# A change to a kernel

A Trainium2 kernel in raw Bass for eight cores. Each change is traced through the code before it is run; then its result is given, and at the end why.

## The inputs

From the reference program:

~~~python
D_MODEL = 1024
BATCH = 8
SEQ = 2048
DEPTH = 1
DEC_BATCH = 32
DEC_SEQ = 1
PAST_LEN = 16384
HEAD_DIM = 64
A_HEADS = 8
A_GROUPS = ((128, 1), (512, 4), (2048, 16))
A_WIDTH = A_HEADS * HEAD_DIM
B_HEADS = D_MODEL // HEAD_DIM
B_WIDTH = B_HEADS * HEAD_DIM
DECAY_LORA = 64
AAA_LORA = 64
GATE_LORA = 160
D_FF = -(-8 * D_MODEL // (3 * 256)) * 256
ROPE_THETA = 10000.0
NORM_EPS = 1e-6
GN_EPS = 64e-5
STREAM_BLOCK = 128
A_COLS = len(A_GROUPS) * 3 * A_WIDTH
SHIFT_COLS = 3 * B_WIDTH + DECAY_LORA + AAA_LORA + GATE_LORA
IN_COLS = A_COLS + SHIFT_COLS + 2 * D_MODEL
def setup_inputs(seed: int = 0) -> dict:
    key = jax.random.key(seed)
    ks = jax.random.split(key, 32)
    nrm = jax.random.normal
    buf_lens = [min(w, PAST_LEN) for (w, _) in A_GROUPS]
    return {
        'x_prompt': nrm(ks[0], (BATCH, SEQ, D_MODEL), jnp.float32),
        'x_sample': nrm(ks[1], (DEC_BATCH, DEC_SEQ, D_MODEL), jnp.float32),
        'cache_kv_g1': nrm(ks[2], (DEPTH, DEC_BATCH, buf_lens[0], 2, A_HEADS, HEAD_DIM), jnp.float32),
        'cache_kv_g2': nrm(ks[3], (DEPTH, DEC_BATCH, buf_lens[1], 2, A_HEADS, HEAD_DIM), jnp.float32),
        'cache_kv_g3': nrm(ks[4], (DEPTH, DEC_BATCH, buf_lens[2], 2, A_HEADS, HEAD_DIM), jnp.float32),
        'state_shift': nrm(ks[5], (DEPTH, DEC_BATCH, SHIFT_COLS), jnp.float32),
        'state_wkv': 0.3 * nrm(ks[6], (DEPTH, DEC_BATCH, B_HEADS, HEAD_DIM, HEAD_DIM), jnp.float32),
        'norm_mix': 1.0 + 0.05 * nrm(ks[7], (DEPTH, D_MODEL), jnp.float32),
        'w_in': nrm(ks[8], (DEPTH, D_MODEL, IN_COLS), jnp.float32) * D_MODEL ** -0.5,
        'mu_shift': jax.random.uniform(ks[9], (DEPTH, SHIFT_COLS), jnp.float32),
        'w0': -1.0 + 0.5 * nrm(ks[10], (DEPTH, B_WIDTH), jnp.float32),
        'w2': 0.5 * nrm(ks[11], (DEPTH, DECAY_LORA, B_WIDTH), jnp.float32) * DECAY_LORA ** -0.5,
        'a0': 0.1 * nrm(ks[12], (DEPTH, B_WIDTH), jnp.float32),
        'a2': 0.5 * nrm(ks[13], (DEPTH, AAA_LORA, B_WIDTH), jnp.float32) * AAA_LORA ** -0.5,
        'g2': nrm(ks[14], (DEPTH, GATE_LORA, B_WIDTH), jnp.float32) * GATE_LORA ** -0.5,
        'k_k': 0.85 + 0.05 * nrm(ks[15], (DEPTH, B_WIDTH), jnp.float32),
        'k_a': 1.0 + 0.05 * nrm(ks[16], (DEPTH, B_WIDTH), jnp.float32),
        'r_k': 0.1 * nrm(ks[17], (DEPTH, B_HEADS, HEAD_DIM), jnp.float32),
        'gn_w': 1.0 + 0.05 * nrm(ks[18], (DEPTH, B_WIDTH), jnp.float32),
        'gn_b': 0.02 * nrm(ks[19], (DEPTH, B_WIDTH), jnp.float32),
        'w_proj_a': nrm(ks[20], (DEPTH, A_WIDTH, D_MODEL), jnp.float32) * A_WIDTH ** -0.5,
        'w_proj_b': nrm(ks[21], (DEPTH, B_WIDTH, D_MODEL), jnp.float32) * B_WIDTH ** -0.5,
        'w_out': nrm(ks[22], (DEPTH, D_MODEL, D_MODEL), jnp.float32) * D_MODEL ** -0.5,
        'norm_ffn': 1.0 + 0.05 * nrm(ks[23], (DEPTH, D_MODEL), jnp.float32),
        'w_gate': nrm(ks[24], (DEPTH, D_MODEL, D_FF), jnp.float32) * D_MODEL ** -0.5,
        'w_up': nrm(ks[25], (DEPTH, D_MODEL, D_FF), jnp.float32) * D_MODEL ** -0.5,
        'w_down': nrm(ks[26], (DEPTH, D_FF, D_MODEL), jnp.float32) * D_FF ** -0.5,
        'norm_final': 1.0 + 0.05 * nrm(ks[27], (D_MODEL,), jnp.float32),
    }
~~~

## The kernel

This version passes the check below. Parts that the changes do not touch are left out, as marked.

~~~python
import numpy as np
from contextlib import ExitStack
import concourse.bass as bass
import concourse.mybir as mybir
from concourse.bass_utils import run_bass_kernel_spmd
F32 = mybir.dt.float32
BF16 = mybir.dt.bfloat16
ALU = mybir.AluOpType
AF = mybir.ActivationFunctionType
AX = mybir.AxisListType
D = 1024
T = 2048
NB = 16
NS = 4
A_COLS = 4608
SH = 3360
# ... lines 17 to 48 left out
    ss_, tt_ = np.arange(128)[:, None], np.arange(128)[None, :]
# ... lines 50 to 59 left out
        self.sem, self.n, self.new, self.at = sem, 0, {}, at
    def by(self, *key):
        self.n += 1
        self.new[key] = self.n
        return self.sem, 1
    def to(self, *key):
        return self.sem, self.at[key] if self.at else 1
def build(tables):
# ... lines 68 to 81 left out
    w_pa_d = din("w_proj_a", [512, D])
    w_pb_d = din("w_proj_b", [D, D])
# ... lines 84 to 119 left out
    w_in_v = w_in_d.rearrange("(kc p) c -> p kc c", p=128)
    counts = {}
    with ExitStack() as st:
        def sem(name):
            return st.enter_context(nc.semaphore(name))
# ... lines 125 to 128 left out
        def sb(stack, name, shape, dt):
            uid[0] += 1
            return stack.enter_context(nc.sbuf_tensor(f"t{uid[0]}_{name}", list(shape), dt))
        ps = st.enter_context(nc.psum_tensor("ps", [128, 4096], F32))
        pb = [ps[:, i * 512:(i + 1) * 512] for i in range(8)]
        pbh = [t_.bitcast(BF16) for t_ in pb]
        ident = sb(st, "ident", [128, 128], F32)
# ... lines 136 to 149 left out
            n.ss = sb(ph, tag + "ss", [128, 4 * (NB + 1)], F32)
# ... lines 151 to 320 left out
        def B_sync(s):
            s.dma_start(out=hT_d, in_=hT[:]).then_inc(d_spill, 16)
            for t in range(NQ + 5):
# ... lines 324 to 374 left out
                for b in ((2 * NB, t) if t == 2 * NB + 1 else (t,) if 2 * NB + 1 < t < NQ else ()):
                    if b >= 2 * NB + 3:
                        s.wait_ge(*BV.to("oq", b - 3))
                    tok = blk(b)[2]
# ... lines 379 to 537 left out
        def B_exp_act(a, b, u):
# ... lines 539 to 542 left out
            for hh in range(4):
                h = 4 * u + hh
                ins = a.activation(out=Pq[u][:, hh, c0:256], in_=pb[4 + 2 * u + hh % 2][:, hh // 2 * 256 + c0:hh // 2 * 256 + 256], func=AF.Exp, scale=0.125,
                                   bias=nm[b % 2][:, h:h + 1], accum_out=nr[b % 3][:, 0, 512 + h:513 + h])
# ... lines 547 to 597 left out
        def B_pool(p):
# ... lines 599 to 601 left out
            for t in range(NQ + 4):
# ... lines 603 to 620 left out
                if t == 2 * NB:
# ... lines 622 to 625 left out
                    for q in range(3):
                        src = A_COLS + q * 1024
# ... lines 628 to 787 left out
        NU, LAG_P, LAG_C, LAG_O = 32, 4, 5, 9
        DP, DV, DA, DG = count("DP"), count("DV"), count("DA"), count("DG")
        d_dc, d_dc2, d_dcp = sem("d_rwkv_const"), sem("d_rwkv_const2"), sem("d_rwkv_const_cast")
        d_hc, d_ob, d_wkvp = [sem(f"d_hchunk{i}") for i in range(2)], [sem(f"d_ob_out{i}") for i in range(2)], sem("d_wkvp_out")
# ... lines 792 to 796 left out
        cols8 = sb(dx, "cols8", [128, 5, 8], F32)
        gnc = sb(dx, "gnc", [128, 2, 8], F32)
        hw0, ha0, c2ka, hrk = [sb(dx, n_, [128, 8], F32) for n_ in ("hw0", "ha0", "c2ka", "hrk")]
# ... lines 800 to 802 left out
        bo2 = sb(dx, "bo2", [128, 2], F32)
        cen = sb(dx, "cen", [128, 128], F32)
# ... lines 805 to 809 left out
        with ExitStack() as ph2:
            AR = [sb(ph2, f"AR{i}", [128, 4, 2, 512], BF16) for i in range(3)]
            Bf = [sb(ph2, f"Bf{i}", [128, 4, 512], BF16) for i in range(2)]
            Kf = [sb(ph2, f"Kf{i}", [128, 4, 512], BF16) for i in range(2)]
            G1 = [sb(ph2, f"G1{i}", [128, 8, 2, 64], BF16) for i in range(2)]
# ... lines 815 to 818 left out
            rr, kq, kk, kk2, dec, al, kf = [sb(ph2, n_, [128, 512], F32) for n_ in ("rr", "kq", "kk", "kk2", "dec", "al", "kf")]
# ... lines 820 to 826 left out
            G2 = [sb(ph2, f"G2{i}", [128, 8, 2, 64], BF16) for i in range(2)]
            BK = [sb(ph2, f"BK{i}", [128, 2, 8, 64], BF16) for i in range(2)]
            Vt2 = [sb(ph2, f"Vt2{i}", [128, 8, 64], BF16) for i in range(2)]
# ... lines 830 to 833 left out
            Uu = [sb(ph2, f"Uu{i}", [128, 4, 64], BF16) for i in range(2)]
            Mst = sb(ph2, "Mst", [128, 4, 64], F32)
            Mtm = sb(ph2, "Mtm", [128, 4, 64], F32)
            M0 = [sb(ph2, f"M0{i}", [128, 4, 64], BF16) for i in range(4)]
            ysb = sb(ph2, "ysb", [128, 512], F32)
            yc = [sb(ph2, f"yc{i}", [128, 4, 512], F32) for i in range(2)]
            var = sb(ph2, "var", [128, 4, 8], F32)
            rstd = [sb(ph2, f"rstd{i}", [128, 4, 8], F32) for i in range(2)]
            bv = sb(ph2, "bv", [128, 512], F32)
            so = sb(ph2, "so", [128, 512], F32)
            ob = [Wr[:, 14592:15104], sb(ph2, "ob1", [128, 512], BF16)[:]]
        E0, E1, C0_, C1, C2 = 0, 1, 5, 6, 7
# ... lines 846 to 860 left out
        for e_ in range(NU):
            for lt_, _ in tiles_of(e_):
                first_tile[e_, lt_] = len(first_tile)
        order = list(first_tile)
        def D_pool(p):
            for dst, src in ((bonesb[:], bones_d), (eye2, i64x2_d), (maskG[:], maskG_d), (maskL[:], maskL_d)):
# ... lines 867 to 872 stand in the diff
                if i >= 2:
                    p.wait_ge(*DV.to("mix", *order[i - 2]))
                if n:
                    p.wait_ge(*DG.to("save", e - 4, lt))
# ... lines 877 to 882 stand in the diff
                if lt == 8 + a_:
                    cg = e // 4
                    b4 = "p (b t) -> p b t"
                    p.wait_ge(*DA.to("gam", e))
                    p.wait_ge(*DV.to("mix", e, 4 + a_))
                    p.tensor_tensor(out=AR[cg % 3][:, a_, 1, :].rearrange(b4, b=4), in0=rr[:].rearrange(b4, b=4), in1=gam[:, :, 1:129], op=ALU.mult).then_inc(*DG.by("R", e))
                    p.wait_ge(*DA.to("ginv", e))
                    p.wait_ge(*DV.to("k2", e))
                    p.tensor_tensor(out=Kf[cg % 2][:, a_, :], in0=kf[:], in1=dec[:], op=ALU.mult).then_inc(*DG.by("KT", e))
                if hh == 0 and n == 3 and lt == 8 + a_:
                    p.wait_ge(*DP.to("proj", e, lt))
                    for q in range(3):
                        src = A_COLS + q * 1024 + 512 + a_ * 128
                        p.dma_start(out=Ws[:, :, q * 512 + a_ * 128:q * 512 + (a_ + 1) * 128], in_=w_in_v[:, :, src:src + 128]).then_inc(d_ws[a_], 16)
            p.wait_ge(*DP.to("proj", NU - 1, 11))
# ... lines 898 to 909 stand in the diff
            p.wait_ge(d_dcp, 64)
        def D_sync(s):
            s.dma_start(out=hc[0][:], in_=hT_d[:, :, 0:512]).then_inc(d_hc[0], 16)
            for dst, src in ((mu_c[:], mu_c_d), (cols8[:], cols8_d), (w2a2[:], w2a2_d), (bo2[:], bo2_d)):
                s.dma_start(out=dst, in_=src).then_inc(d_dc, 16)
            for dst, src in ((cen[:], cen_d), (gnc[:], gnc_d), (g2a[:], g2_d[0:128, :]), (g2b[:], g2_d[128:160, :])):
                s.dma_start(out=dst, in_=src).then_inc(d_dc2, 16)
            for t in range(NU + LAG_O):
                hh, n, a_, cg = unit(t)
                if t % 4 == 0 and cg < 7:
                    if t:
                        s.wait_ge(*DP.to("proj", t - 1, 11))
                    k = (cg + 1) % 4
                    s.dma_start(out=hc[(cg + 1) % 2][:], in_=hT_d[:, :, k * 512:(k + 1) * 512]).then_inc(d_hc[(cg + 1) % 2], 16)
                if t < 16 and a_ == 0:
                    s.wait_ge(*DA.to("lw", t))
                    s.dma_start(out=lw_d[n], in_=lw[:]).then_inc(d_lwout, 16)
                if 16 <= t < NU and a_ == 1:
                    s.wait_ge(*DP.to("gate", 4 * (cg - 3) + 3))
# ... lines 929 to 937 stand in the diff
                    oh, on, oa, _ = unit(o)
                    s.wait_ge(*DV.to("ob", o))
                    s.dma_start(out=obT_d[:, 4 * oh + oa, on * 512:(on + 1) * 512], in_=ob[o % 2]).then_inc(d_ob[o % 2], 16)
                if t < 16 and a_ == 2:
                    s.wait_ge(*DV.to("xh", t))
                    s.dma_start(out=xg_d[n, 0:128, :], in_=xg[cg % 3][:]).then_inc(d_xgout, 16)
                    s.dma_start(out=xg_d[n, 128:160, :], in_=xh[cg % 3][:]).then_inc(d_xgout, 16)
                if 15 <= t < NU - 1 and a_ == 3:
                    s.wait_ge(*DP.to("al", t))
                    s.wait_ge(d_lwout, 64)
                    s.dma_start(out=lw[:], in_=lw_d[(t - 15) // 4]).then_inc(d_lwin, 16)
            s.wait_ge(d_ob[0], 16 * 16)
            s.wait_ge(d_ob[1], 16 * 16)
            s.wait_ge(d_wkvp, 32)
        def D_tensor(pe):
            def mm(out, lhsT, rhs, start=True, stop=True):
                return pe.matmul(out, lhsT=lhsT, rhs=rhs, start=start, stop=stop, skip_group_check=True)
            def hv(hp):
                return slice(hp * 64, (hp + 1) * 64)
            def proj(e, lt, bk):
                cg = e // 4
# ... lines 959 to 961 left out
            def grams(p, src, key):
                cg, q = p // 4, p % 4
                for j in range(2):
                    tok = slice(q * 128 + j * 64, q * 128 + j * 64 + 64)
# ... lines 966 to 969 left out
            def step(p, k):
                for g in range(8):
                    for hp in range(2):
                        lo = slice(0 if k < 5 else 1, 1 if k == 1 else 2)
                        ins = mm(S01[hv(hp), g, lo, :], Lt[hv(hp), g, :], NW[hv(hp), g, lo, :] if k > 1 else G1[p % 2][hv(hp), g, lo, :])
                ins.then_inc(*DP.by("NW", p, k))
                if k < 6:
                    for g in range(8):
                        for hp in range(2):
                            ins = mm(S2[hv(hp), g * 64:(g + 1) * 64], NW[hv(hp), g, 0, :] if k > 1 else G1[p % 2][hv(hp), g, 0, :], Lt[hv(hp), g, :])
                    ins.then_inc(*DP.by("L", p, k))
            def rhs_rows(c, j):
                cg, q, b_ = c // 4, c % 4, c % 2
                if j == 0:
                    pe.wait_ge(*DV.to("W", c, 5))
                tok = slice(q * 128 + j * 64, q * 128 + j * 64 + 64)
# ... lines 986 to 998 left out
            def solve_rows(c, j):
                pe.wait_ge(*DA.to("R", c, j))
                for a_ in range(4):
                    for hp in range(2):
                        ins = mm(pb[C0_][hv(hp), 256 + a_ * 64:256 + (a_ + 1) * 64], Wf[c % 2][hv(hp), j * 4 + a_, :], Rh[hv(hp), a_, :])
                ins.then_inc(*DP.by("U", c, j))
            def state(c, j):
                b_ = c % 2
                for a_ in range(4):
                    for hp in range(2):
                        mm(pb[C1][hv(hp), a_ * 64:(a_ + 1) * 64], BK[b_][hv(hp), 1, j * 4 + a_, :], Vt2[b_][hv(hp), j * 4 + a_, :], j == 0 and a_ == 0, False)
                pe.wait_ge(*DA.to("U", c, j))
                for a_ in range(4):
                    for hp in range(2):
                        ins = mm(pb[C1][hv(hp), a_ * 64:(a_ + 1) * 64], BK[b_][hv(hp), 0, j * 4 + a_, :], Uu[j][hv(hp), a_, :], False, a_ == 3)
# ... lines 1014 to 1028 stand in the diff
            for t in range(NU + LAG_O):
                e, p, c, o = t, t - LAG_P, t - LAG_C, t - LAG_O
                if t == LAG_C:
                    pe.wait_ge(d_dc2, 64)
                isE, isP, isC, isO = e < NU, 0 <= p < NU, 0 <= c < NU, o >= 0
                hh, n, a_, cg = unit(e)
                oh, on, oa, og = unit(o)
                if isE:
                    if a_ == 0:
                        pe.wait_ge(d_hc[cg % 2], 16 * (cg // 2 + 1))
                    if n == 0:
                        if hh == 0 and a_ == 0:
                            pe.wait_ge(d_ws[4], 64)
                        elif hh:
                            pe.wait_ge(d_ws[a_], 48)
                    if n == 3:
# ... lines 1045 to 1051 stand in the diff
                        ins.then_inc(*DP.by("praw", e))
                    if a_ == 0 and hh == 0:
                        if e:
                            pe.wait_ge(*DV.to("A", e - 1))
                        proj(e, 12, E1)
                    if a_ == 2 and hh == 0:
                        pe.wait_ge(*DV.to("A", e - 1))
                        proj(e, 13, E1)
                        pe.wait_ge(*(DA.to("Vt2", p - 1) if p >= 1 else DA.to("al", e - 1)))
                        proj(e, 14, E0)
                        pe.wait_ge(*DV.to("mix", e, 14))
                    elif e:
                        pe.wait_ge(*(DA.to("Vt2", p - 1) if p >= 1 else DA.to("al", e - 1)))
                    proj(e, a_, E0)
                if isP:
                    if p % 4 == 0:
                        pe.wait_ge(*DV.to("A", p + 3))
                        pe.wait_ge(*DG.to("KT", p + 3))
                    if p:
                        pe.wait_ge(*DV.to("W", p - 1, 5))
                    grams(p, Bf, "G1")
                if isC:
                    if c:
                        pe.wait_ge(*DA.to("U", c - 1, 1))
# ... lines 1076 to 1082 stand in the diff
                        pe.wait_ge(*DV.to("ob", o - 1))
                    mm(pb[C2][:, :], bonesb[:], rk[og % 3][:, oa, :]).then_inc(*DP.by("bonus", o))
                if isE:
                    if a_ == 0 and hh == 0:
                        pe.wait_ge(*DV.to("mix", e, 12))
                    elif a_ == 2 and hh == 0:
                        pe.wait_ge(*DV.to("mix", e, 13))
# ... lines 1090 to 1092 left out
                if isC:
                    solve_rows(c, 0)
                if isP:
                    if p:
                        pe.wait_ge(*DA.to("L", p - 1, 5))
                    cp, q = p // 4, p % 4
                    for j in range(2):
                        tok = slice(q * 128 + j * 64, q * 128 + j * 64 + 64)
                        for ap in range(4):
                            for hp in range(2):
                                ins = mm(S2[hv(hp), (j * 4 + ap) * 64:(j * 4 + ap + 1) * 64], AR[cp % 3][hv(hp), ap, 0, tok], Bf[cp % 2][hv(hp), ap, tok])
                    ins.then_inc(*DP.by("L0", p))
                if isE:
                    pe.wait_ge(*DV.to("mix", e, a_))
# ... lines 1107 to 1113 stand in the diff
                if isP:
                    pe.wait_ge(*DV.to("G1", p))
# ... lines 1116 to 1126 stand in the diff
                        pe.wait_ge(d_lwin, 16 * (n + 1))
                    else:
                        pe.wait_ge(*DA.to("lw", e - a_))
                    ac = slice((4 * hh + a_) * 128, (4 * hh + a_ + 1) * 128)
                    mm(pb[E1][:, :], w2a2[0:64, ac], lw[0:64, :]).then_inc(*DP.by("dec", e))
                if isC:
                    rhs_rows(c, 1)
                if isP:
                    pe.wait_ge(*DV.to("G2", p))
                    pe.wait_ge(*DV.to("L0", p))
                    step(p, 1)
# ... lines 1138 to 1142 left out
                if isP:
# ... lines 1144 to 1148 left out
                    for s_, src in enumerate((Bf, Kf)):
                        for j in range(2):
                            tok = slice(q * 128 + j * 64, q * 128 + j * 64 + 64)
# ... lines 1152 to 1158 left out
                if isC:
                    state(c, 1)
                if isP:
                    if isE:
                        pe.wait_ge(*DA.to("al", e))
                    else:
                        pe.wait_ge(*DA.to("Vt2", p - 1))
                    vtt = pbh[E0].rearrange("p (g t) -> p g t", g=16)
                    for j in range(2):
                        tok = slice(q * 128 + j * 64, q * 128 + j * 64 + 64)
                        for ap in range(4):
# ... lines 1170 to 1175 stand in the diff
                        pe.wait_ge(d_xgin, 32 * (on + 1))
# ... lines 1177 to 1193 stand in the diff
                        pe.wait_ge(*DA.to("BK", p))
                    else:
                        pe.wait_ge(*DA.to("dec", e))
                    for b_ in range(4):
                        for hp in range(2):
# ... lines 1199 to 1237 stand in the diff
                isE, isP, isC = e < NU, 0 <= p < NU, 0 <= c < NU
                hh, n, a_, cg = unit(e)
                def shifted(lt):
                    i = first_tile[e, lt]
                    ct, bk = gct(hh, lt), dict(tiles_of(e))[lt]
                    a.wait_ge(*DP.to("proj", e, lt))
                    if i >= 2:
                        a.wait_ge(*DV.to("mix", *order[i - 2]))
                        a.wait_ge(*DG.to("save", *order[i - 2]))
                    a.activation(out=tmix[i % 2][0:wide(lt), 1:513], in_=pb[bk][0:wide(lt), :], func=AF.Identity, scale=mu_c[0:wide(lt), ct:ct + 1]).then_inc(*DA.by("tmix", e, lt))
                if isE:
# ... lines 1249 to 1269 left out
                if isC:
                    a.wait_ge(*DP.to("R", c, 0))
                    a.copy(out=Rh[:].rearrange("p a i -> p (a i)"), in_=pb[C0_][:, 0:256]).then_inc(*DA.by("R", c, 0))
                if isE:
                    shifted(4 + a_)
                if isC:
                    a.wait_ge(*DP.to("U", c, 0))
                    a.copy(out=Uu[0][:].rearrange("p a i -> p (a i)"), in_=pb[C0_][:, 256:512]).then_inc(*DA.by("U", c, 0))
                if isE:
                    shifted(8 + a_)
                    a.wait_ge(*DV.to("mix", e, 4 + a_))
                    if e:
# ... lines 1282 to 1287 stand in the diff
                        a.wait_ge(*DG.to("KT", e - 1))
                    a.activation(out=dec[:], in_=pb[E1][:, :], func=AF.Tanh, scale=0.5, bias=hw0[:, 4 * hh + a_:4 * hh + a_ + 1]).then_inc(*DA.by("dec", e))
                if isC:
                    a.wait_ge(*DP.to("R", c, 1))
                    a.copy(out=Rh[:].rearrange("p a i -> p (a i)"), in_=pb[C0_][:, 0:256]).then_inc(*DA.by("R", c, 1))
                if isP:
                    evac_NL(a, p, 1)
                if isE:
                    a.wait_ge(*DP.to("al", e))
# ... lines 1297 to 1302 stand in the diff
                if isP:
                    a.wait_ge(*DP.to("BK", p))
                    a.copy(out=BK[p % 2][:].rearrange("p s g t -> p (s g t)"), in_=pbh[E1]).then_inc(*DA.by("BK", p))
                if isE:
                    a.wait_ge(*DV.to("cs", e, 3))
                    d4 = dec[:].rearrange("p (b t) -> p b t", b=4)
                    a.activation(out=gam[:, :, 1:129], in_=d4, func=AF.Exp, scale=-C0D / 2).then_inc(*DA.by("gam", e))
                    a.activation(out=gC[cg % 3][:, a_, :], in_=d4[:, :, 127], func=AF.Exp, scale=-C0D / 2).then_inc(*DA.by("gC", e))
                if isP:
                    evac_NL(a, p, 2)
                    a.wait_ge(*DP.to("Vt2", p))
                    a.copy(out=Vt2[p % 2][:].rearrange("p g t -> p (g t)"), in_=pbh[E0][:, 0:512]).then_inc(*DA.by("Vt2", p))
                if isE:
                    a.wait_ge(*DA.to("gC", e))
                    a.activation(out=dec[:], in_=dec[:], func=AF.Exp, scale=C0D / 2, bias=cst[:, 0:1]).then_inc(*DA.by("ginv", e))
# ... lines 1318 to 1337 stand in the diff
        def evac_NL(a, p, k):
            if k < 5:
                a.wait_ge(*DP.to("L", p, k))
                a.copy(out=NW[:, :, 0, :], in_=S01[:, :, 0, :]).then_inc(*DA.by("N", p, k))
            else:
                a.wait_ge(*DP.to("L", p, k))
            a.copy(out=Lt[:].rearrange("p g t -> p (g t)"), in_=S2[:, :]).then_inc(*DA.by("L", p, k))
        def D_vector(v):
            def tt_(out, in0, in1, op=ALU.mult):
                return v.tensor_tensor(out=out, in0=in0, in1=in1, op=op)
            def settled(*key):
                v.wait_ge(*DV.to(*key))
# ... lines 1350 to 1357 left out
                v.tensor_scalar(out=dst, in0=src, scalar1=s1, scalar2=s2, op0=ALU.mult, op1=ALU.add).then_inc(*DV.by("col"))
# ... lines 1359 to 1364 left out
            for t in range(NU + LAG_O):
                e, p, c, o = t, t - LAG_P, t - LAG_C, t - LAG_O
                isE, isP, isC, isO = e < NU, 0 <= p < NU, 0 <= c < NU, o >= 0
                hh, n, a_, cg = unit(e)
                oh, on, oa, og = unit(o)
                if o == 0:
                    v.wait_ge(d_dc2, 64)
                def col(i):
                    return cols8[:, i, 4 * hh + a_:4 * hh + a_ + 1]
                def mix(lt, dst):
                    i = first_tile[e, lt]
                    w_, ct, bk = wide(lt), gct(hh, lt), dict(tiles_of(e))[lt]
# ... lines 1377 to 1382 stand in the diff
                    settled("Mzero", c)
                if isE:
                    if a_ == 0 and hh == 0:
                        if e:
                            v.wait_ge(*DP.to("al", e - 1))
                            v.wait_ge(d_lwout, 16 * n)
                        mix(12, lw[:])
                    if a_ == 2 and hh == 0:
                        if n == 3:
                            v.wait_ge(d_xgout, 96)
                        mix(13, xg[cg % 3][:])
# ... lines 1394 to 1397 left out
                if isP:
                    v.wait_ge(*DP.to("G1", p))
                    tt_(G1[p % 2][:], S01, maskG8).then_inc(*DV.by("G1", p))
                if isO:
                    v.wait_ge(*DP.to("bonus", o))
                    tt_(bv[:], pb[C2][:, :], Vf[og % 3][:, oa, :]).then_inc(*DV.by("bv", o))
                if isE:
                    mix(4 + a_, kq[:])
                if isP:
                    v.wait_ge(*DP.to("L0", p))
                    tt_(Lt[:], S2[:, :].rearrange("p (g t) -> p g t", g=8), maskL8).then_inc(*DV.by("L0", p))
                    settled("G1", p)
# ... lines 1410 to 1417 stand in the diff
                if isP:
# ... lines 1419 to 1436 stand in the diff
                    v.wait_ge(*DP.to("M", c, 1))
                    fl = "p a i -> p (a i)"
                    tt_(Mtm[:].rearrange(fl), pb[C1][:, 0:256], Mst[:].rearrange(fl), ALU.add).then_inc(*DV.by("Mtm", c))
                    settled("Mtm", c)
                    gcb = gC[c // 4 % 3][:, :, c % 4:c % 4 + 1].broadcast_to([128, 4, 64])
                    tt_(M0[2 * ((c + 1) % 2)][:], Mtm[:], gcb).then_inc(*DV.by("M0", c, 1))
                    tt_(Mst[:], Mtm[:], gcb).then_inc(*DV.by("Mst", c))
                if isP:
                    evac_W(v, p, 1)
                if isE:
                    v.wait_ge(*DP.to("ss", e))
                    v.tensor_scalar(out=dinv[:], in0=pb[C1][:, 256:264], scalar1=1e-24, scalar2=None, op0=ALU.max).then_inc(*DV.by("ssmax", e))
# ... lines 1449 to 1460 stand in the diff
                    if a_ == 2 and hh == 0:
# ... lines 1462 to 1473 stand in the diff
                    v.wait_ge(*DP.to("ss", e))
                    v.scalar_tensor_tensor(out=kk2[:].rearrange(v4_, b=4), in0=kk[:].rearrange(v4_, b=4), scalar=-1.0, in1=gam[:, :, 0:128], op0=ALU.mult, op1=ALU.mult).then_inc(*DV.by("A0", e))
                    v.wait_ge(*DP.to("D2", e))
                    settled("A0", e)
# ... lines 1478 to 1493 stand in the diff
            v.tensor_tensor(out=dst, in0=S01[:, :, 1, :], in1=NW[:, :, 1, :], op=ALU.add).then_inc(*DV.by("W", p, k))
        XP, XV, XA = count("XP"), count("XV"), count("XA")
        d_xin, d_xshift, d_xs, d_xsn = sem("d_x_in"), sem("d_shift_out"), sem("d_wkvs_out"), sem("d_wkvs_in")
        d_xr, d_xb = sem("d_xrows_out"), sem("d_xrows_in")
# ... lines 1498 to 1510 left out
        Wpb = actT[:, 0:4, :].rearrange("p a t -> p (a t)")[:, 0:8192].rearrange("p (k c) -> p k c", k=8)
        Wpa = actT[:, 4:6, :].rearrange("p a t -> p (a t)")[:, 0:4096].rearrange("p (k c) -> p k c", k=4)
        Wout = actT[:, 8:12, :].rearrange("p a t -> p (a t)")[:, 0:8192].rearrange("p (k c) -> p k c", k=8)
        XA_, XB_ = 6, 7
        with ExitStack() as ph:
            pad1 = sb(ph, "pad1", [128, 512], BF16)
            Wg = sb(ph, "Wg", [128, 8, 2048], BF16)
# ... lines 1518 to 1552 left out
        def X_tensor(pe, i):
            def mm(out, lhsT, rhs, start=True, stop=True):
                return pe.matmul(out, lhsT=lhsT, rhs=rhs, start=start, stop=stop, skip_group_check=True)
# ... lines 1556 to 1619 left out
        def X_vector(v, i):
            def tt_(out, in0, in1, op=ALU.mult):
                return v.tensor_tensor(out=out, in0=in0, in1=in1, op=op)
            def settled(*key):
                v.wait_ge(*XV.to(*key))
# ... lines 1625 to 1669 left out
                v.tensor_scalar(out=kax[:], in0=ps4(96), scalar1=1e-24, scalar2=None, op0=ALU.max).then_inc(*XV.by("ssmax"))
# ... lines 1671 to 1724 left out
        d_e1, d_e2, d_x1o = sem("d_E1_W"), sem("d_Wout"), [sem(f"d_x1_out{i}") for i in range(4)]
# ... lines 1726 to 1740 left out
        def E1_tensor(pe):
            pe.wait_ge(d_e1, 128)
            for ch in range(5):
                n_, _ = chunk(ch)
                s_ = ch % 2
# ... lines 1746 to 1800 left out
        def E2_sync(s):
            s.dma_start(out=nF.g_bc[:], in_=norm_ffn_d.partition_broadcast(128)).then_inc(nF.d_g, 16)
            for i in range(NB + 3):
                if i <= NB:
                    src = x_d[i * 128:(i + 1) * 128, :] if i < NB else xs_d
# ... lines 1806 to 1835 left out
        def add_proj(v, n, i):
            v.wait_ge(n.d_x[i % n.nx], 16 * (i // n.nx + 1))
            for hf in range(2):
                cols = slice(hf * 512, (hf + 1) * 512)
# ... lines 1840 to 1890 left out
        def E4_sync(s):
            for i in range(NB + 2):
# ... lines 1893 to 1895 left out
                if i:
                    k = i - 1
                    dst, rows = (y_d[k * 128:(k + 1) * 128, :], 128) if k < NB else (ys_d, NS)
# ... lines 1899 to 2002 left out
def kernel(**inputs):
# ... lines 2004 to 2035 left out
    R = res.results
# ... lines 2037 to 2043 left out
    wkvp = np.stack([np.asarray(R[c]["wkv_p"]) for c in range(8)], 0).reshape(1, 8, 16, 64, 64).astype(np.float32)
# ... lines 2045 to 2048 left out
~~~

## The check

Each version is built for the chip and then run in the instruction-level simulator with its race detector on. The run must end, and the outputs must be finite and agree with the reference within bounds. A version can fail by a data race, a semaphore race, a deadlock, NaN or inf, wrong values, a read of memory that it has not written, or a refusal by the build. The simulator fills memory that was never written with NaN and refuses most reads of bytes that still belong to an earlier tile.

## Change 1, to the kernel above

~~~diff
--- before.py
+++ after.py
@@ -867,6 +867,11 @@
                 p.dma_start(out=dst, in_=src).then_inc(d_dcp, 16)
             p.memset(carry[:], 0.0).then_inc(*DG.by("carry0"))
             p.wait_ge(*DG.to("carry0"))
+            def normed(o):
+                oa, og = o % 4, o // 4
+                v4 = yc[og % 2][:, :, oa * 128:(oa + 1) * 128].rearrange("p b (h i) -> p b h i", h=2)
+                p.wait_ge(*DV.to("rstd", og))
+                p.tensor_tensor(out=v4, in0=v4, in1=rstd[og % 2][:, :, 2 * oa:2 * oa + 2].unsqueeze(3).broadcast_to([128, 4, 2, 64]), op=ALU.mult).then_inc(*DG.by("yn", o))
             for i, (e, lt) in enumerate(order):
                 hh, n, a_, _ = unit(e)
                 w_ = wide(lt)
@@ -877,6 +882,8 @@
                     p.tensor_copy(out=tmix[i % 2][0:w_, 0:1], in_=carry[0:w_, lt:lt + 1]).then_inc(*DG.by("restore", e, lt))
                 else:
                     p.memset(tmix[i % 2][0:w_, 0:1], 0.0).then_inc(*DG.by("restore", e, lt))
+                if lt == 4 + a_ and e >= LAG_O:
+                    normed(e - LAG_O)
                 p.wait_ge(*DA.to("tmix", e, lt))
                 p.wait_ge(*DG.to("restore", e, lt))
                 p.tensor_copy(out=carry[0:w_, lt:lt + 1], in_=tmix[i % 2][0:w_, 512:513]).then_inc(*DG.by("save", e, lt))
@@ -898,12 +905,15 @@
             p.wait_ge(*DP.to("D2", NU - 1))
             p.wait_ge(*DV.to("A", NU - 1))
             p.wait_ge(*DG.to("KT", NU - 1))
-            for q in range(2):
-                cols = slice(q * 512, (q + 1) * 512)
-                p.dma_start(out=Wpa[:, :, cols], in_=w_pa_d.rearrange("(kc p) c -> p kc c", p=128)[:, :, cols]).then_inc(d_e1, 16)
-                p.dma_start(out=Wpb[:, :, cols], in_=w_pb_d.rearrange("(kc p) c -> p kc c", p=128)[:, :, cols]).then_inc(d_e1, 16)
-            for q in range(4):
-                p.dma_start(out=Wg[:, :, q * 512:(q + 1) * 512], in_=w_in_v[:, :, A_COLS + SH + q * 512:A_COLS + SH + (q + 1) * 512]).then_inc(d_e1, 16)
+            for i, o in enumerate(range(NU - LAG_O, NU)):
+                normed(o)
+                if i < 4:
+                    cols = slice(i // 2 * 512, (i // 2 + 1) * 512)
+                    dst, src = ((Wpa, w_pa_d), (Wpb, w_pb_d))[i % 2]
+                    p.dma_start(out=dst[:, :, cols], in_=src.rearrange("(kc p) c -> p kc c", p=128)[:, :, cols]).then_inc(d_e1, 16)
+                elif i < 8:
+                    cols = slice((i - 4) * 512, (i - 3) * 512)
+                    p.dma_start(out=Wg[:, :, cols], in_=w_in_v[:, :, A_COLS + SH + (i - 4) * 512:A_COLS + SH + (i - 3) * 512]).then_inc(d_e1, 16)
             for i in range(4):
                 p.wait_ge(d_ws[i], 48)
             p.wait_ge(d_ws[4], 64)
@@ -929,9 +939,9 @@
                     s.wait_ge(d_xgout, 128)
                     s.dma_start(out=xg[cg % 3][:], in_=xg_d[n, 0:128, :]).then_inc(d_xgin, 16)
                     s.dma_start(out=xh[cg % 3][:], in_=xg_d[n, 128:160, :]).then_inc(d_xgin, 16)
-                if t >= LAG_C and (t - LAG_C) % 16 == 15:
-                    s.wait_ge(*DV.to("wkvp", t - LAG_C))
-                    h0 = (t - LAG_C) // 16 * 8
+                if t > LAG_C and (t - LAG_C) % 16 == 0:
+                    s.wait_ge(*DV.to("wkvp", t - LAG_C - 1))
+                    h0 = (t - LAG_C - 1) // 16 * 8
                     s.dma_start(out=wkv_p_d[h0:h0 + 8].rearrange("h i j -> i h j"), in_=ysb[0:64, :].rearrange("p (h j) -> p h j", h=8)).then_inc(d_wkvp, 16)
                 if t >= LAG_O:
                     o = t - LAG_O
@@ -1014,15 +1024,16 @@
                 ins.then_inc(*DP.by("M", c, j))
             def outputs(c):
                 cg, q, b_ = c // 4, c % 4, c % 2
-                for j in range(2):
-                    tok = slice(q * 128 + j * 64, q * 128 + j * 64 + 64)
-                    for a_ in range(4):
+                for a_ in range(4):
+                    for s_ in range(2):
                         for k in range(3):
                             for hp in range(2):
-                                lhsT, rhs = ((M0[2 * (c % 2) + j][hv(hp), a_, :], AR[cg % 3][hv(hp), a_, 1, tok]),
-                                             (Uu[j][hv(hp), a_, :], G1[b_][hv(hp), j * 4 + a_, 1, :]),
-                                             (Vt2[b_][hv(hp), j * 4 + a_, :], G2[b_][hv(hp), j * 4 + a_, 1, :]))[k]
-                                ins = mm(pb[C2][hv(hp), a_ * 128 + j * 64:a_ * 128 + j * 64 + 64], lhsT, rhs, k == 0, k == 2)
+                                j = hp ^ s_
+                                tok = slice(q * 128 + j * 64, q * 128 + j * 64 + 64)
+                                lhsT, rhs = ((AR[cg % 3][hv(hp), a_, 1, tok], M0[2 * (c % 2) + j][hv(hp), a_, :]),
+                                             (G1[b_][hv(hp), j * 4 + a_, 1, :], Uu[j][hv(hp), a_, :]),
+                                             (G2[b_][hv(hp), j * 4 + a_, 1, :], Vt2[b_][hv(hp), j * 4 + a_, :]))[k]
+                                ins = mm(pb[C2][hv(j), a_ * 128 + hp * 64:a_ * 128 + hp * 64 + 64], lhsT, rhs, k == 0, k == 2)
                 ins.then_inc(*DP.by("y", c))
             pe.wait_ge(d_dc, 64)
             pe.wait_ge(d_dcp, 64)
@@ -1045,7 +1056,7 @@
                         lts = [a_, 4 + a_, 8 + a_] + ([12, 13, 14] if hh == 0 and a_ == 0 else [])
                         if a_:
                             pe.wait_ge(*DA.to("praw", e - 1, 4 if e == 13 else 2))
-                        pe.wait_ge(*DV.to("var", c - 1))
+                        pe.wait_ge(*DV.to("ssmax", e - 1))
                         for i, lt in enumerate(lts):
                             for kc in range(8):
                                 ins = mm(pb[C1][0:wide(lt), 272 + 8 * i:280 + 8 * i], Ws[:, kc, lt * 128:lt * 128 + wide(lt)], hx[:, kc, :], kc == 0, kc == 7)
@@ -1076,7 +1087,7 @@
                     rhs_rows(c, 0)
                 if isO:
                     if c - 1 < NU:
-                        pe.wait_ge(*DA.to("yc", c - 1))
+                        pe.wait_ge(*DV.to("yc", c - 1))
                         if c % 16 == 0:
                             pe.wait_ge(*DV.to("wkvp", c - 1))
                     else:
@@ -1107,7 +1118,7 @@
                     proj(e, 8 + a_, E0)
                 if isC:
                     if c:
-                        pe.wait_ge(*DV.to("var", c - 1))
+                        pe.wait_ge(*(DV.to("ssmax", t - 1) if t <= NU else DV.to("Mtm", c - 1)))
                     if isE and n == 3:
                         pe.wait_ge(*DA.to("praw", e, 4 if e == 12 else 2))
                     state(c, 0)
@@ -1116,11 +1127,10 @@
                     grams(p, Kf, "G2")
                 if isO:
                     pe.wait_ge(*DV.to("bv", o))
-                    pe.wait_ge(*DV.to("rstd", og))
+                    pe.wait_ge(*DG.to("yn", o))
                     for b_ in range(4):
-                        for hp in range(2):
-                            ins = mm(pb[C2][hv(hp), b_ * 128:(b_ + 1) * 128], rstd[og % 2][:, b_, 2 * oa + hp:2 * oa + hp + 1].broadcast_to([128, 64]), ident[:])
-                    ins.then_inc(*DP.by("rbc", o))
+                        ins = pe.transpose(pb[C2][:, b_ * 128:(b_ + 1) * 128], yc[og % 2][:, b_, oa * 128:(oa + 1) * 128], ident[:])
+                    ins.then_inc(*DP.by("yT", o))
                 if isE:
                     pe.wait_ge(*DV.to("mix", e, 4 + a_))
                     if hh:
@@ -1170,6 +1180,17 @@
                             for hp in range(2):
                                 ins = pe.transpose(vtt[hv(hp), j * 4 + ap, :], Vf[cp % 3][hv(hp), ap, tok], identb[hv(hp), hv(hp)])
                     ins.then_inc(*DP.by("Vt2", p))
+                if isE:
+                    pe.wait_ge(*DA.to("kk2", e))
+                    if isC:
+                        pe.wait_ge(*DV.to("Mtm", c))
+                    for b_ in range(4):
+                        ins = mm(pb[C1][:, 256 + 2 * b_:258 + 2 * b_], kk2[:, b_ * 128:(b_ + 1) * 128], bo2[:])
+                    ins.then_inc(*DP.by("ss", e))
+                if isP:
+                    pe.wait_ge(*DV.to("W", p, 1))
+                    pe.wait_ge(*DA.to("L", p, 2))
+                    step(p, 3)
                 if isO:
                     pe.wait_ge(*DV.to("so", o))
                     if oh:
@@ -1177,17 +1198,10 @@
                     oc = slice((4 * oh + oa) * 128, (4 * oh + oa + 1) * 128)
                     mm(pb[C2][:, :], g2a[:, oc], xg[og % 3][:], True, False)
                     mm(pb[C2][:, :], g2b[:, oc], xh[og % 3][:], False, True).then_inc(*DP.by("gate", o))
-                if isE:
-                    pe.wait_ge(*DA.to("kk2", e))
-                    if isC:
-                        pe.wait_ge(*DV.to("Mtm", c))
-                    for b_ in range(4):
-                        ins = mm(pb[C1][:, 256 + 2 * b_:258 + 2 * b_], kk2[:, b_ * 128:(b_ + 1) * 128], bo2[:])
-                    ins.then_inc(*DP.by("ss", e))
-                if isP:
-                    pe.wait_ge(*DV.to("W", p, 1))
-                    pe.wait_ge(*DA.to("L", p, 2))
-                    step(p, 3)
+                if isP:
+                    pe.wait_ge(*DV.to("W", p, 2))
+                    pe.wait_ge(*DA.to("L", p, 3))
+                    step(p, 4)
                 if isE:
                     pe.wait_ge(*DV.to("D2", e))
                     if isP:
@@ -1199,39 +1213,25 @@
                             ins = mm(pb[E1][hv(hp), b_ * 128:(b_ + 1) * 128], dinv[:, 2 * b_ + hp:2 * b_ + hp + 1].broadcast_to([128, 64]), ident[:])
                     ins.then_inc(*DP.by("D2", e))
                 if isP:
-                    pe.wait_ge(*DV.to("W", p, 2))
-                    pe.wait_ge(*DA.to("L", p, 3))
-                    step(p, 4)
+                    pe.wait_ge(*DV.to("W", p, 3))
+                    pe.wait_ge(*DA.to("L", p, 4))
+                    step(p, 5)
                 if isC:
                     if isO:
                         pe.wait_ge(*DV.to("ob", o))
                     elif c:
-                        pe.wait_ge(*DA.to("yc", c - 1))
+                        pe.wait_ge(*DV.to("yc", c - 1))
                     outputs(c)
-                if isP:
-                    pe.wait_ge(*DV.to("W", p, 3))
-                    pe.wait_ge(*DA.to("L", p, 4))
-                    step(p, 5)
-                if isC:
-                    pe.wait_ge(*DA.to("y", c))
-                    mm(pb[C2][:, :], cen[:], ysb[:]).then_inc(*DP.by("yc", c))
                 if isP:
                     pe.wait_ge(*DV.to("W", p, 4))
                     pe.wait_ge(*DA.to("L", p, 5))
                     step(p, 6)
-                if isC:
-                    pe.wait_ge(*DA.to("ysq", c))
-                    if c:
-                        pe.wait_ge(*DV.to("var", c - 1))
+                if isC and c % 16 == 15:
+                    pe.wait_ge(*DV.to("Mst", c))
+                    pe.wait_ge(*DV.to("yc", c))
                     for ap in range(4):
-                        ins = mm(pb[C1][:, 264 + 2 * ap:266 + 2 * ap], ysb[:, ap * 128:(ap + 1) * 128], bo2[:])
-                    ins.then_inc(*DP.by("var", c))
-                    if c % 16 == 15:
-                        pe.wait_ge(*DV.to("Mst", c))
-                        pe.wait_ge(*DA.to("yc", c))
-                        for ap in range(4):
-                            ins = pe.transpose(pb[C2][0:64, ap * 128:(ap + 1) * 128], Mst[:, ap, :], ident[:])
-                        ins.then_inc(*DP.by("wkvp", c))
+                        ins = pe.transpose(pb[C2][0:64, ap * 128:(ap + 1) * 128], Mst[:, ap, :], ident[:])
+                    ins.then_inc(*DP.by("wkvp", c))
         def D_scalar(a):
             for t in range(NU + LAG_O):
                 e, p, c = t, t - LAG_P, t - LAG_C
@@ -1282,6 +1282,7 @@
                         a.wait_ge(*DP.to("ss", e - 1))
                         a.wait_ge(*DV.to("A", e - 1))
                     a.activation(out=kk2[:], in_=kq[:], func=AF.Square, scale=cols8[:, 2, 4 * hh + a_:4 * hh + a_ + 1]).then_inc(*DA.by("kk2", e))
+                    a.activation(out=kk[:], in_=kq[:], func=AF.Copy, scale=cols8[:, 2, 4 * hh + a_:4 * hh + a_ + 1]).then_inc(*DA.by("kk", e))
                     a.wait_ge(*DP.to("dec", e))
                     if e:
                         a.wait_ge(*DV.to("BT", e - 1))
@@ -1297,6 +1298,8 @@
                     if e:
                         a.wait_ge(*DV.to("BT", e - 1))
                     a.activation(out=al[:], in_=pb[E0][:, :], func=AF.Tanh, scale=0.5, bias=ha0[:, 4 * hh + a_:4 * hh + a_ + 1]).then_inc(*DA.by("al", e))
+                    a.wait_ge(*DA.to("al", e))
+                    a.activation(out=kf[:], in_=al[:], func=AF.Identity, scale=cols8[:, 3, 4 * hh + a_:4 * hh + a_ + 1], bias=c2ka[:, 4 * hh + a_:4 * hh + a_ + 1]).then_inc(*DA.by("kf", e))
                 if isC:
                     a.wait_ge(*DP.to("U", c, 1))
                     a.copy(out=Uu[1][:].rearrange("p a i -> p (a i)"), in_=pb[C0_][:, 256:512]).then_inc(*DA.by("U", c, 1))
@@ -1318,20 +1321,14 @@
                 if isP:
                     evac_NL(a, p, 3)
                     evac_NL(a, p, 4)
+                if isP:
+                    evac_NL(a, p, 5)
                 if isC:
-                    a.wait_ge(*DP.to("y", c))
+                    q, cc = c % 4, c // 4
+                    a.wait_ge(*DV.to("yc", c))
                     if c == 16:
                         a.wait_ge(d_wkvp, 16)
-                    a.copy(out=ysb[:], in_=pb[C2][:, :]).then_inc(*DA.by("y", c))
-                if isP:
-                    evac_NL(a, p, 5)
-                if isC:
-                    a.wait_ge(*DP.to("yc", c))
-                    a.activation(out=ysb[:], in_=pb[C2][:, :], func=AF.Square, scale=0.125).then_inc(*DA.by("ysq", c))
-                    q, cc = c % 4, c // 4
-                    if c >= 8 and q == 0:
-                        a.wait_ge(*DV.to("so", c - 5))
-                    a.copy(out=yc[cc % 2][:, :, q * 128:(q + 1) * 128], in_=pb[C2][:, :].rearrange("p (a t) -> p a t", a=4)).then_inc(*DA.by("yc", c))
+                    a.activation(out=ysb[:], in_=yc[cc % 2][:, q, :], func=AF.Square, scale=0.125).then_inc(*DA.by("ysq", c))
                     if q == 3:
                         a.wait_ge(*DV.to("var", c))
                         a.activation(out=rstd[cc % 2][:], in_=var[:], func=AF.Sqrt, bias=cst[:, 1:2]).then_inc(*DA.by("std", cc))
@@ -1377,6 +1374,16 @@
                     v.wait_ge(*DA.to("tmix", e, lt))
                     v.wait_ge(*DG.to("restore", e, lt))
                     v.scalar_tensor_tensor(out=dst, in0=pb[bk][0:w_, :], scalar=omm_c[0:w_, ct:ct + 1], in1=tmix[i % 2][0:w_, 0:512], op0=ALU.mult, op1=ALU.add).then_inc(*DV.by("mix", e, lt))
+                if 0 <= c - 1 < NU:
+                    v.wait_ge(*DA.to("ysq", c - 1))
+                    v.tensor_reduce(out=var[:, (c - 1) % 4, :], in_=ysb[:].rearrange("p (h i) -> p h i", h=8), axis=AX.X, op=ALU.add).then_inc(*DV.by("var", c - 1))
+                    if c % 4 == 0:
+                        v.wait_ge(*DA.to("std", c // 4 - 1))
+                        v.reciprocal(out=rstd[(c // 4 - 1) % 2][:], in_=rstd[(c // 4 - 1) % 2][:]).then_inc(*DV.by("rstd", c // 4 - 1))
+                    if c % 16 == 0:
+                        v.wait_ge(*DP.to("wkvp", c - 1))
+                        settled("var", c - 1)
+                        v.tensor_copy(out=ysb[0:64, :], in_=pb[C2][0:64, :]).then_inc(*DV.by("wkvp", c - 1))
                 if isC and c % 16 == 0:
                     v.memset(Mst[:], 0.0).then_inc(*DV.by("Mst0", c))
                     v.memset(M0[2 * (c % 2)][:], 0.0).then_inc(*DV.by("Mzero", c))
@@ -1410,8 +1417,6 @@
                     tt_(NW[:, :, 1, :], G1[p % 2][:, :, 0, :], eye8, ALU.add).then_inc(*DV.by("W", p, 0))
                 if isE:
                     mix(8 + a_, Vf[cg % 3][:, a_, :])
-                    settled("mix", e, 4 + a_)
-                    v.tensor_scalar(out=kk[:], in0=kq[:], scalar1=col(2), scalar2=None, op0=ALU.mult).then_inc(*DV.by("kk", e))
                 if isC:
                     v.wait_ge(*DP.to("M", c, 0))
                     tt_(M0[2 * (c % 2) + 1][:].rearrange("p a i -> p (a i)"), pb[C1][:, 0:256], Mst[:].rearrange("p a i -> p (a i)"), ALU.add).then_inc(*DV.by("M0", c, 0))
@@ -1419,18 +1424,16 @@
                     v.wait_ge(*DP.to("G2", p))
                     tt_(G2[p % 2][:], S01, maskG8).then_inc(*DV.by("G2", p))
                 if isO:
-                    v.wait_ge(*DP.to("rbc", o))
-                    v.scalar_tensor_tensor(out=so[:], in0=yc[og % 2][:, oa, :], scalar=gnc[:, 0, 4 * oh + oa:4 * oh + oa + 1], in1=pb[C2][:, :], op0=ALU.mult, op1=ALU.mult).then_inc(*DV.by("so", o))
-                    settled("so", o)
-                    v.scalar_tensor_tensor(out=so[:], in0=so[:], scalar=gnc[:, 1, 4 * oh + oa:4 * oh + oa + 1], in1=bv[:], op0=ALU.add, op1=ALU.add).then_inc(*DV.by("sb", o))
+                    v.wait_ge(*DP.to("yT", o))
+                    settled("bv", o)
+                    v.scalar_tensor_tensor(out=so[:], in0=pb[C2][:, :], scalar=gnc[:, 0, 4 * oh + oa:4 * oh + oa + 1], in1=bv[:], op0=ALU.mult, op1=ALU.add).then_inc(*DV.by("so", o))
                 if isE:
                     v.wait_ge(*DA.to("dec", e))
                     for b_ in range(4):
                         blk = slice(b_ * 128, (b_ + 1) * 128)
                         v.tensor_tensor_scan(out=dec[:, blk], data0=cst[:, 3:4].broadcast_to([128, 128]), data1=dec[:, blk], initial=0.0, op0=ALU.add, op1=ALU.add).then_inc(*DV.by("cs", e, b_))
-                    v.wait_ge(*DA.to("al", e))
-                    v.tensor_scalar(out=kf[:], in0=al[:], scalar1=col(3), scalar2=c2ka[:, 4 * hh + a_:4 * hh + a_ + 1], op0=ALU.mult, op1=ALU.add).then_inc(*DV.by("kf", e))
-                    settled("kf", e)
+                    v.wait_ge(*DA.to("kf", e))
+                    settled("mix", e, 4 + a_)
                     tt_(kf[:], kq[:], kf[:]).then_inc(*DV.by("k2", e))
                     settled("k2", e)
                 if isC:
@@ -1449,12 +1452,6 @@
                     settled("ssmax", e)
                     v.reciprocal(out=dinv[:], in_=dinv[:]).then_inc(*DV.by("D2", e))
                     v.scalar_tensor_tensor(out=rk[cg % 3][:, a_, :], in0=rr[:], scalar=hrk[:, 4 * hh + a_:4 * hh + a_ + 1], in1=kf[:], op0=ALU.mult, op1=ALU.mult).then_inc(*DV.by("rk", e))
-                if isO:
-                    v.wait_ge(*DP.to("gate", o))
-                    if o >= 2:
-                        v.wait_ge(d_ob[o % 2], 16 * (o // 2))
-                    settled("sb", o)
-                    tt_(ob[o % 2], so[:], pb[C2][:, :]).then_inc(*DV.by("ob", o))
                 if isP:
                     evac_W(v, p, 2)
                 if isE:
@@ -1462,12 +1459,19 @@
                         v.wait_ge(*DA.to("xh", e))
                         v.tensor_scalar(out=xg[cg % 3][:], in0=xg[cg % 3][:], scalar1=0.5, scalar2=0.5, op0=ALU.mult, op1=ALU.add).then_inc(*DV.by("xg", e))
                         v.tensor_scalar(out=xh[cg % 3][:], in0=xh[cg % 3][:], scalar1=0.5, scalar2=0.5, op0=ALU.mult, op1=ALU.add).then_inc(*DV.by("xh", e))
+                    v.wait_ge(*DA.to("kk", e))
                     v.scalar_tensor_tensor(out=al[:], in0=al[:], scalar=1.0, in1=kk[:], op0=ALU.add, op1=ALU.mult).then_inc(*DV.by("B0", e))
                     v.wait_ge(*DA.to("gam", e))
                     v4_ = "p (b t) -> p b t"
                     v.wait_ge(*DA.to("ginv", e))
                     settled("B0", e)
                     tt_(Bf[cg % 2][:, a_, :], al[:], dec[:]).then_inc(*DV.by("BT", e))
+                if isO:
+                    v.wait_ge(*DP.to("gate", o))
+                    if o >= 2:
+                        v.wait_ge(d_ob[o % 2], 16 * (o // 2))
+                    settled("so", o)
+                    v.scalar_tensor_tensor(out=ob[o % 2], in0=so[:], scalar=gnc[:, 1, 4 * oh + oa:4 * oh + oa + 1], in1=pb[C2][:, :], op0=ALU.add, op1=ALU.mult).then_inc(*DV.by("ob", o))
                 if isP:
                     evac_W(v, p, 3)
                 if isE:
@@ -1478,16 +1482,17 @@
                     tt_(AR[cg % 3][:, a_, 0, :], kk2[:], pb[E1][:, :]).then_inc(*DV.by("A", e))
                 if isP:
                     evac_W(v, p, 4)
+                if isC:
+                    cc, q = c // 4, c % 4
+                    y8 = pb[C2][:, :].rearrange("p (h i) -> p h i", h=8)
+                    v.wait_ge(*DP.to("y", c))
+                    v.tensor_reduce(out=var[:, q, :], in_=y8, axis=AX.X, op=ALU.add).then_inc(*DV.by("ym", c))
+                    settled("ym", c)
+                    if c >= 8 and q == 0:
+                        v.wait_ge(*DP.to("yT", c - 5))
+                    v.scalar_tensor_tensor(out=yc[cc % 2][:, q, :].rearrange("p (h i) -> p h i", h=8), in0=var[:, q, :].unsqueeze(2).broadcast_to([128, 8, 64]), scalar=-1.0 / 64, in1=y8, op0=ALU.mult, op1=ALU.add).then_inc(*DV.by("yc", c))
+                if isP:
                     evac_W(v, p, 5)
-                if isC:
-                    v.wait_ge(*DP.to("var", c))
-                    v.tensor_copy(out=var[:, c % 4, :], in_=pb[C1][:, 264:272]).then_inc(*DV.by("var", c))
-                    if c % 4 == 3:
-                        v.wait_ge(*DA.to("std", c // 4))
-                        v.reciprocal(out=rstd[c // 4 % 2][:], in_=rstd[c // 4 % 2][:]).then_inc(*DV.by("rstd", c // 4))
-                    if c % 16 == 15:
-                        v.wait_ge(*DP.to("wkvp", c))
-                        v.tensor_copy(out=ysb[0:64, :], in_=pb[C2][0:64, :]).then_inc(*DV.by("wkvp", c))
         def evac_W(v, p, k):
             v.wait_ge(*(DA.to("N", p, k + 1) if k < 4 else DP.to("NW", p, k + 1)))
             dst = NW[:, :, 1, :] if k < 5 else Wf[p % 2][:]
~~~

### Trace

1. Diff, in order.
 - D_pool: new `normed(o)`, in place on `yc`, reading `rstd`, signalling DG "yn". It is called in-loop for e>=9, and o=23..31 are interleaved with the eight `d_e1` DMAs.
 - D_sync: the wkvp store moves one trip later.
 - D_tensor `outputs`: operands swapped, y now token-major in `pb[C2]`.
 - D_tensor waits: praw, state and bonus change.
 - D_tensor order: rbc becomes transposes "yT"; ss, step 3, gate, step 4 and step 5 reorder; the `cen` and var matmuls go.
 - D_scalar: `kk` and `kf` computed here; y copies go; `ysq` reads `yc`.
 - D_vector: var/rstd/wkvp go to the head of the next trip; new "ym" and "yc"; `so` and `ob` refactored.

2. Does `outputs` keep its values? Old: M0ᵀ·AR gives [i, tok]. New: `lhsT=AR[...tok]`, `rhs=M0`, giving [tok, i] at partitions `hv(j)`, columns a_*128+hp*64. The G1/Uu and G2/Vt2 pairs swap alike. The two j and two hp values fill all 128 partitions and 512 columns.
 Flags: at s_=0 the open groups are (hp 0, j 0) and (hp 1, j 1), in different quadrants. At s_=1 they are (0,1) and (1,0), again apart. Each three-matmul group ends before another `start` in its quadrants, so the zero-region rule of the Trainium skill (PSUM) is kept.

3. Can PE writes collide? At the s_ switch, hp=1, j=1 is followed by hp=0, j=1: different row tiles in the same bank and quadrants. The Trainium skill's PSUM page warns that different row tiles must not access one bank × quadrant at the same time, and that software must keep them apart. It also says matmuls start and complete in program order. No semaphore lies between these two. This remains open as a hardware hazard; whether the check models overlap inside one queue cannot be read from the lines.

4. Is the normalisation equal? V: ym = sum over 64 columns; yc = ym·(-1/64)+y, with one PSUM input. A: Square(0.125·yc), and its sum over 64 is the variance. Layout `var[:, q, h]`, h=2a_+hp. `normed` takes `yc[:, b, oa*128..]` times `rstd[:, b, 2oa..2oa+2]`: shapes [128,4,2,64], b=q. The transposes bring block b to channels × tokens b*128. Then so=yT·gnw+bv and ob=(so+gnb)·gate, as before.

5. `var` reuse. yc(c) reads ym; `var` (c) overwrites it only after DA ysq(c), which waits DV yc(c). Sqrt waits DV var(c). ym(c+1), with q=0, comes after V has waited DA std at c%4==0. Closed.

6. `yc` hazards. Group 0 is written at t=5..8; rstd(0) at t=9's head (c=4); `normed(0)` runs at e=9 after `DV.to("rstd", og)`. yT(0) waits yn(0). Group 2 begins at c=8 (t=13), waiting DP yT(3), which PE issued at t=12 after yn(3). Middle: c=16 waits yT(11). Last: c=28 waits yT(23), whose yn comes from the Pool tail's first trip. At trip t Pool touches og=(t-9)//4 and V touches (t-5)//4, opposite parity. `rstd` rewrites come behind those same yT waits.

7. Can Pool stall the loop? At e=9, `normed(0)` waits rstd(0), which V reaches at the head of t=9 after ysq(3) and std(0), both from A's t=8. Those need no Pool work of e=9. "restore" is signalled before `normed`, and the two preceding saves are done. Tail: A(31) and KT(31) come at t=31, then PE at t=32 waits yn(23), which Pool gives without waiting for a PE trip past 31 (og=5). rstd(7) comes at t=37, and yn(28) is needed at t=37 after that head. No cycle. The tail issues i=0..7, eight DMAs, sum 128, as `X`/`E1` expects; they only come later than before.

8. PE/V/A order within trip t. PE: ss, step 3, gate, step 4, D2, step 5, outputs, step 6. V: W1, D2, W2, BT, ob, W3, A, W4, yc, W5. W2 needs N3 from step 3; gate needs so, earlier; step 4 needs W2 and L3; W3 needs N4 from step 4; step 5 needs W3; W4 needs NW5; outputs needs ob, already passed; step 6 needs W4 and L5. A runs evac 3, 4, 5, then waits yc. Every wait points backwards. At q=3 A waits var(c), from V's next head, after V's W5, which needs step 6 and hence L5 already issued.

9. Bank C1. state(c,0) waits ssmax(t-1) for t<=32, and Mtm(c-1) from t=33. DV is one counter, and ssmax(t-1) follows Mtm(c-1) in V. c=0 (t=5) has no such wait, but PE had waited DV D2(4), behind ssmax(4). ss(e) waits Mtm(c). Praw's ssmax(e-1) covers the earlier reader.

10. Bank C2. bonus waits yc(c-1), plus wkvp(c-1) at c=16 and c=32. Transposes wait bv; gate waits so; outputs waits ob or yc(c-1). wkvp waits yc(c). V reads each before the next write, and A no longer reads this bank.

11. `ysb`. wkvp(15) copies at t=21 after `settled("var", 15)`; ysq(16) waits `d_wkvp` 16; D_sync at t=21 stores h0=0, and at t=37 wkvp(31) with h0=8. D_sync's earlier visible waits (gate of o<=11, ob(11)) belong to t<=20. `Mst` memset at c=16 follows V's DP wkvp wait. ysq(c) waits yc(c), later than var(c-1).

12. `kk`, `kf` on A. kk(e) is written after DV A(e-1), covering both readers; V waits DA kk before B0, and the next kq write is later still. kf(e) follows DG KT(e-1) and DV BT(e-1), which is behind rk(e-1); it waits its own "al". V waits DA kf before k2, so B0's overwrite of `al` is behind the read. `c2ka` is older in DV than the mix A has waited for. Scale as a [128,1] pointer is legal for ACTIVATE per the Trainium skill; for Copy specifically it mentions separate operand handling without details, so a small doubt stays.

13. Operand legality. `normed` uses SBUF only, as GpSimd requires, with three free dimensions, like the masked G1 product on V. `ident` and `yc` are both F32 for the transposes. No allocation grows.

14. Weighing. No certain fault was met. The riskiest new access is Pool's in-place write of `yc`, closed by `p.wait_ge(*DV.to("rstd", og))`, `pe.wait_ge(*DG.to("yn", o))` and the yT(c-5) wait. The residual risks are the row-tile change of step 3 and Copy with a pointer scale. The forecast is a pass.

Verdict before the run: it passes the check (chance of passing: 77 in 100).

### Result

The version failed with a data race.

~~~text
PsumBankConflict: PSUM bank conflict (core 0): PE WRITE(ps) and the earlier PE WRITE(ps) both use PSUM bank 7, partitions 64-95, and nothing orders them: the earlier instruction is PE instruction #4477 and engine PE is only synchronized with PE instructions through #4431. PSUM collision: two Tensor Engine matmuls from different row tiles (stationary operands at SBUF partitions 64 and 0, tiling mode 64x64) write the same PSUM bank quadrant (partitions 64-127 and 64-127) without ordering. The PE array runs different row tiles of one tiling mode concurrently; on trn2 this is NRT error 1004 (PSUM_COLLISION) at 4 or more fp32 columns per matmul and silently wrong sums at 1-2 columns.
Prior Instruction I-7515 :  PE Matmult out=[dt.float32@ps_set+265792:[[4096, 64], [1, 64]]] in=[dt.bfloat16@t134_Vt20_set+33024:[[512, 64], [1, 64]], dt.bfloat16@t130_G20_set+66112:[[1024, 64], [1, 64]]] start_tensor_calc=False stop_tensor_calc=True tile_size=(64, 64) tile_position=(64, 64) 
Current Instruction I-7516 :  PE Matmult out=[dt.float32@ps_set+265728:[[4096, 64], [1, 64]]] in=[dt.bfloat16@t146_M01_set:[[256, 64], [1, 64]], dt.bfloat16@t91_AR0_set+576:[[4096, 64], [1, 64]]] start_tensor_calc=True stop_tensor_calc=False tile_size=(64, 64) tile_position=(0, 64) 
~~~

## Trying a fix

Step 3 found it. I-7515 is `a_` 0, `hp` 1, `j` 1, `k` 2 from row tile 64; I-7516 is `hp` 0, `j` 1, `k` 0 from row tile 0. Both write bank 7, partitions 64-127, and synchronization reaches only #4431. One completion wait must separate all `s_` 0 and `s_` 1 writes.

~~~diff
--- before.py
+++ after.py
@@ -1025,6 +1025,8 @@
             def outputs(c):
                 cg, q, b_ = c // 4, c % 4, c % 2
-                for a_ in range(4):
-                    for s_ in range(2):
+                for s_ in range(2):
+                    if s_:
+                        pe.wait_ge(*DP.to("yh", c))
+                    for a_ in range(4):
                         for k in range(3):
                             for hp in range(2):
@@ -1035,5 +1037,5 @@
                                              (G2[b_][hv(hp), j * 4 + a_, 1, :], Vt2[b_][hv(hp), j * 4 + a_, :]))[k]
                                 ins = mm(pb[C2][hv(j), a_ * 128 + hp * 64:a_ * 128 + hp * 64 + 64], lhsT, rhs, k == 0, k == 2)
-                ins.then_inc(*DP.by("y", c))
+                    ins.then_inc(*DP.by("y" if s_ else "yh", c))
             pe.wait_ge(d_dc, 64)
             pe.wait_ge(d_dcp, 64)
~~~

Within one `s_` half each row tile keeps to its own 64 output partitions, and the wait on "yh" covers the first half before the tiles swap. The later bank users already wait for "yc". The increment precedes its own wait, so no cycle arises, and both build passes count it alike. Column ranges stay disjoint and each three-matmul group stays closed. The remaining risk is a second fault elsewhere in the large change that this race hid. Chance of passing: 80 in 100.

The patched version passed the check.

The run confirms that swapping the loops and adding the "yh" wait removes the collision and that no second fault shows in the check; the patched version was not run on a chip. It cures the fault with one wait per `outputs` call. "One completion wait must" is too strong: with the swapped loops one wait or an explicit drain between the two halves does, and with the loops left in their first order, a wait at every change of `s_`, the one between two values of `a_` included, would also do. No other printed place needs mending.

## Why change 1 failed

The rule is on the Trainium skill's PSUM page and in the message: different row tiles must not write one bank and quadrant at once, and software has to order them. Before the change `lhsT`, `rhs` and output all lay on `hv(hp)`, so each row tile kept its own quadrants. The new output on `hv(j)`, with `j = hp ^ s_`, gave that up.

The trace in hindsight. Step 3 found the exact pair, "hp=1, j=1 is followed by hp=0, j=1", and cited the rule, then left it open because "whether the check models overlap inside one queue cannot be read from the lines". Beside the rule it set that matmuls "start and complete in program order", as though that might order the two writes. The same PSUM page reports the measured case of two TensorE writes from different row tiles raising the error, which settles it.

Step 14 then ranked this below the `yc` write, as one of the "residual risks", and so its forecast of a pass was wrong.

Step 2's zero-region reasoning is sound, and it still holds in the patched version, but it concerns the flags and not the collision.

To carry over. When a change to sub-128 matmuls lets the output's partitions vary apart from the operands' start partitions, list the matmuls by row tile, bank and quadrant, including pairs with other matmuls between them. Wherever the row tile changes within one tiling mode on the same bank and quadrant, require an explicit drain or a wait, direct or through another engine, that is met only after the earlier tile's writes have completed; issue order on TensorE does not provide it.
